# A change to a kernel

A Trainium2 kernel in Tile. Each change is traced through the code before it is run; then its result is given, and at the end why.

## The inputs

From the reference program:

~~~python
D_MODEL = 1024
BATCH = 1
SEQ = 1024
DEPTH = 2
CTX_LEN = 256
GRID_W = 64
D_GROUP = D_MODEL // 4
HG_HEADS = 4
HG_DK = D_GROUP // HG_HEADS
HG_DV = D_GROUP // HG_HEADS
HG_CHUNK = 16
RET_HEADS = 4
RET_DK = D_GROUP // RET_HEADS
RET_DV = D_GROUP // RET_HEADS
RET_CHUNK = 64
ROPE_BASE = 10000.0
GDN_HEADS = 4
GDN_DK = D_GROUP // GDN_HEADS
GDN_DV = D_GROUP // GDN_HEADS
GDN_CHUNK = 64
CONV_K = 3
S5_GROUP = 16
S5_GROUPS = D_GROUP // S5_GROUP
S5_STATE = 64
D_FF = 4 * D_MODEL
N_MOD = 6
EPS = 1e-6
LB_FLOOR = 1e-30
IN_SIZES = (D_GROUP, D_GROUP, D_GROUP, 2 * D_GROUP,
            D_GROUP, D_GROUP, D_GROUP, D_GROUP,
            3 * D_GROUP, D_GROUP, 2 * GDN_HEADS, 2 * GDN_HEADS,
            D_GROUP)
D_IN = sum(IN_SIZES)
kernel_name = 'hybrid_parallel_heads_dit_block'
F32 = jnp.float32
_first_inputs = setup_inputs
_narrow_inputs = setup_inputs
~~~

The reference program's inputs, by name, type and shape:

~~~text
x: float32 [1, 1024, 1024]
c: float32 [1, 1024]
ctx: float32 [1, 256, 1024]
c_ctx: float32 [1024]
mod_w: float32 [2, 1024, 6144]
mod_b: float32 [2, 6144]
norm1_g: float32 [2, 1024]
norm2_g: float32 [2, 1024]
w_in: float32 [2, 1024, 3600]
hgrn_lb_logits: float32 [2, 2, 256]
hgrn_norm_g: float32 [2, 64]
ret_decay_logit: float32 [2, 2, 4]
gdn_conv_w: float32 [2, 3, 3, 768]
gdn_a_log: float32 [2, 2, 4]
gdn_dt_bias: float32 [2, 2, 4]
gdn_norm_g: float32 [2, 64]
s5_lam_re: float32 [2, 2, 16, 64]
s5_lam_im: float32 [2, 2, 16, 64]
s5_log_dt: float32 [2, 2, 16]
s5_b_re: float32 [2, 16, 64, 16]
s5_b_im: float32 [2, 16, 64, 16]
s5_c_re: float32 [2, 16, 16, 64]
s5_c_im: float32 [2, 16, 16, 64]
s5_d: float32 [2, 256]
s5_glu_w: float32 [2, 256, 256]
s5_glu_b: float32 [2, 256]
w_out: float32 [2, 1024, 1024]
mlp_w1: float32 [2, 1024, 4096]
mlp_w2: float32 [2, 4096, 1024]
final_norm_g: float32 [1024]
~~~

## The kernel

This version passes the check below. Parts that the changes do not touch are left out, as marked.

~~~python
import math
import numpy as np
import concourse.bass as bass
import concourse.tile as tile
from concourse import mybir
F32 = mybir.dt.float32
F32R = mybir.dt.float32r
AF = mybir.ActivationFunctionType
ALU = mybir.AluOpType
MULT, ADD, SUB = ALU.mult, ALU.add, ALU.subtract
L, D, T, TC, TL = 2, 1024, 1280, 256, 1024
EPS = 1e-6
def host_consts():
# ... lines 14 to 16 left out
    c['ident'] = np.eye(128, dtype=f)
# ... lines 18 to 46 left out
def mx(k, name):
    tag, bufs = k.mxt
    return k.psum.tile([128, 512], F32, name=name, tag=tag, bufs=bufs)
def mc(k, name):
    return k.psum.tile([128, 512], F32, name=name, tag='mc', bufs=k.nmc)
def sums(k, p, weight, x):
    for i in range(4):
        q = slice(32 * i, 32 * i + 32)
        m = k.nc.tensor.matmul(p[q], weight, x[:, i * 128:i * 128 + 128], start=True, stop=True, tile_position=(0, 32 * i))
    return m
def gnorm(k, l, o, gtile, seg, eps, gv, kt, eq=None):
    nc = k.nc
    t0 = seg * 256
    tp = k.tp
    gate = tp.tile([128, 2, 256], F32, name='gn_gate', tag='gn_gate', bufs=2)
    nc.sync.dma_start(gate, k.z[l][gtile:gtile + 2, :, t0:t0 + 256].rearrange('k p t -> p k t'))
    sq = tp.tile([128, 512], F32, name='gn_sq', tag='gn_sq', bufs=1)
    nc.scalar.activation(sq.rearrange('p (k t) -> p k t', k=2), o, AF.Square)
    p2 = mx(k, 'gn_ss')
    k.pace('gn', sums(k, p2[:, 0:128], k.c['heads'], sq))
    sm = tp.tile([128, 128], F32, name='gn_sm', tag='gn_sm', bufs=1)
    nc.scalar.activation(sm, p2[:, 0:128], AF.Copy)
    nc.tensor.transpose(p2[:, 128:256], sm, k.c['ident'])
    ss = p2[:, 128:256].rearrange('p (c m) -> p c m', m=32)[:, :, 0:2]
    ms = tp.tile([128, 8], F32, name='gn_ms', tag='gn_ms', bufs=2)
    mv = ms.rearrange('p (c y) -> p c y', y=2)
    if eq is None:
        nc.vector.tensor_scalar(mv, ss, 1.0 / 64, float(eps), op0=MULT, op1=ADD)
    else:
        nc.vector.scalar_tensor_tensor(mv, ss, 1.0 / 64, eq[:, seg], op0=MULT, op1=ADD)
    r = tp.tile([128, 8], F32, name='gn_r', tag='gn_r', bufs=2)
    nc.gpsimd.tensor_tensor(r, ms, k.mhalf[:, :8], op=ALU.pow)
    th = tp.tile([128, 2, 256], F32, name='gn_th', tag='gn_sq', bufs=1)
# ... lines 80 to 88 stand in the diff
            m = nc.tensor.matmul(p3[:, tl, pr * 128:pr * 128 + 128], k.c['sel8'][:, tl * 2 + pr], rt, start=True, stop=True)
    k.pace('gn', m)
    nc.vector.tensor_tensor(o, o, p3, op=MULT)
    nc.vector.scalar_tensor_tensor(o, o, 0.5 if gv is None else gv, gate, op0=MULT, op1=MULT)
    nc.sync.dma_start(k.a[l][kt:kt + 2, :, t0:t0 + 256].rearrange('k p t -> p k t'), o)
def piped(gens):
    live = []
    for g in gens:
        live = [g] + live
        live = [x for x in live if next(x, live) is not live]
        yield
    while live:
        live = [x for x in live if next(x, live) is not live]
        yield
def pipe(gens):
    for _ in piped(gens):
        pass
def bwd_next(c, nctx, n):
    if c < nctx:
        return c + 1 if c + 1 < nctx else None
    return c + 1 if c + 1 < n else 0
def bwd_order(nctx, n):
    return list(range(nctx - 1, -1, -1)) + list(range(n - 1, nctx - 1, -1))
Y2 = (slice(0, 64), slice(64, 128))
XY = ((0, 0), (1, 1), (0, 1), (1, 0))
def hgrn(k, l, need_ctx):
    nc = k.nc
    tp = k.tp
    SB = tp.tile([128, 10, 2, 64], F32, name='hg_S', tag='hg_S')
    CD = tp.tile([128, 2, 2, 10], F32, name='hg_cd', tag='hg_cd')
# ... lines 119 to 124 left out
    def products(key, query, other=0):
# ... lines 126 to 128 left out
        for y in range(2):
            nc.scalar.activation(z[Y2[y], y].rearrange('p (b two s) -> p b two s', two=two, s=s), query[Y2[y]], AF.Copy)
        ps = mx(k, 'hg_pa')
# ... lines 132 to 138 left out
    def stage1(sg):
# ... lines 140 to 154 left out
        if full:
# ... lines 156 to 166 left out
            A = tp.tile([128, 8, 2, 64], F32, name='hg_A', tag='hg_A', bufs=1)
# ... lines 168 to 171 left out
        for li, s in enumerate((1, 2, 4, 8, 16, 32, 64)):
            nb = 256 // s
            if full:
                kp = tp.tile([128, 512], F32, name='hg_kp', tag='hg_kp', bufs=2)
                nc.scalar.activation(kp.rearrange('p (b two s) -> p b two s', two=2, s=s), pick(KK, s, 0, 512, 0), AF.Copy)
# ... lines 177 to 179 left out
                else:
                    for x in range(2):
                        nc.scalar.activation(A[Y2[x], :, 1 - x], ps[Y2[x]], AF.Copy)
                        nc.vector.tensor_copy(A[Y2[x], :, x], AD[Y2[x]])
# ... lines 184 to 188 left out
            sh = [128, nb, s]
            nc.gpsimd.tensor_tensor(kv4[:, 0, :, 0, :], kv4[:, 0, :, 0, :], bc(tv[:, 0, :, 1:2], sh), op=MULT)
            nc.gpsimd.tensor_tensor(kv4[:, 1, :, 1, :], kv4[:, 1, :, 1, :], bc(tv[:, 1, :, 0:1], sh), op=MULT)
            if full:
                qv4 = Q.rearrange('p d (b two s) -> p d b two s', two=2, s=s)
                nc.vector.tensor_tensor(qv4[:, 0, :, 1, :], qv4[:, 0, :, 1, :], bc(tv[:, 0, :, 0:1], sh), op=MULT)
                nc.vector.tensor_tensor(qv4[:, 1, :, 0, :], qv4[:, 1, :, 0, :], bc(tv[:, 1, :, 1:2], sh), op=MULT)
# ... lines 196 to 199 left out
        for c in range(2):
            ps = mx(k, 'hg_pt')
            for h2 in range(2):
                for d in range(2):
                    m = nc.tensor.transpose(ps[:, (h2 * 2 + d) * 128:(h2 * 2 + d) * 128 + 128],
                                            KK[:, d, h2 * 256 + c * 128:h2 * 256 + c * 128 + 128], k.c['ident'])
            k.pace('ht', m)
            kt = tp.tile([128, 2, 2, 2, 64], F32, name='hg_kt', tag='hg_kt', bufs=2)
            nc.scalar.activation(kt.rearrange('p k d y e -> p (k d y e)'), ps, AF.Copy)
            kts.append(kt)
        yield
        ps = mx(k, 'hg_pk')
# ... lines 212 to 220 left out
        nc.scalar.activation(SB[:, sg * 2:sg * 2 + 2].rearrange('p c k v -> p (c k v)'), ps[:, 256:512], AF.Copy)
# ... lines 222 to 234 left out
        ps = mx(k, 'hg_po')
        for h2 in range(2):
            for c in range(2):
                a = h2 * 256 + c * 128
                first = sg + c == 0
                for y in range(2):
                    h = 2 * h2 + y
                    m = nc.tensor.matmul(ps[Y2[y], a:a + 128], V[:, c, h * 64:h * 64 + 64],
                                         A[:, (h2 * 2 + c) * 2 + y].rearrange('p x i -> p (x i)'), start=True, stop=first)
# ... lines 244 to 249 left out
        nc.scalar.activation(OQ[:, 0].rearrange('p k t -> p (k t)'), ps, AF.Copy)
# ... lines 251 to 258 left out
    def stage3(sg):
        O, Qb = OQs[sg][:, 0], OQs[sg][:, 1]
        ps = mx(k, 'hg_po').rearrange('p (k t) -> p k t', k=2)
# ... lines 262 to 280 left out
    yield from piped([stage3(sg) for sg in range(4, 0, -1)])
# ... lines 282 to 286 left out
def ret(k, l, need_ctx):
# ... lines 288 to 295 left out
        V = k.tp.tile([128, 2, 256], F32, name='rt_v', tag='rt_v', bufs=2)
        nc.sync.dma_start(V, k.zr[l][2 * sg:2 * sg + 2].rearrange('n p c -> p n c'))
        return V
    def rope(row, t0):
        x = k.tp.tile([128, 2, 256], F32, name='rt_x', tag='rt_x', bufs=3)
# ... lines 301 to 313 left out
    def stage1(sg):
# ... lines 315 to 319 left out
        ps = mx(k, 'rt_pt')
        for c in range(2):
            for tl in range(2):
                m = nc.tensor.transpose(ps[:, c * 256 + tl * 128:c * 256 + tl * 128 + 128],
                                        kr[:, tl, c * 128:c * 128 + 128], k.c['ident'])
        k.pace('rt', m)
        kt = k.tp.tile([128, 2, 2, 256], F32, name='rt_kt', tag='rt_kt', bufs=1)
        for d in range(2):
            nc.vector.tensor_tensor(kt[:, d].rearrange('p c (h e) -> p c h e', h=4),
                                    ps.rearrange('p (c h e) -> p c h e', c=2, h=4),
                                    bc(k.rkd[:, d, None, :, None], [128, 2, 4, 64]), op=MULT)
        yield
        ps = mx(k, 'rt_pk')
        pv = ps.rearrange('p (c k d v) -> p c k d v', c=2, k=2, d=2)
        for c in range(2):
            for d in range(2):
                for h in range(4):
                    m = nc.tensor.matmul(pv[64 * (h % 2):64 * (h % 2) + 64, c, h // 2, d],
                                         kt[:, d, c, h * 64:h * 64 + 64],
                                         V[:, c, h * 64:h * 64 + 64], start=True, stop=True)
        k.pace('rk', m)
        nc.scalar.activation(S[:, sg * 2:sg * 2 + 2].rearrange('p c k d v -> p (c k d v)'), ps, AF.Copy)
        for c in (2 * sg, 2 * sg + 1):
            chain(c, c - 1 if c else None, 0)
        if sg == 0:
            for c in (1, 0):
                chain(c, bwd_next(c, 2, 10), 1)
    def chain(c, p, d):
        if p is None:
            return
        for tl in range(2):
            nc.vector.scalar_tensor_tensor(S[:, c, tl, d], S[:, p, tl, d], k.rcd[:, l, d, tl:tl + 1],
                                           S[:, c, tl, d], op0=MULT, op1=ADD)
    def stage2(sg):
        V = values(sg)
        kr = k.tp.tile([128, 2, 256], F32, name='rt_kr', tag='rt_kr', bufs=2)
        nc.sync.dma_start(kr.rearrange('p k t -> p (k t)'), k.kr[l][sg])
        q = rope(8, sg * 256)
        QD = k.tp.tile([128, 2, 2, 256], F32, name='rt_qd', tag='rt_qd', bufs=1)
        A = k.tp.tile([128, 2, 2, 2, 128], F32, name='rt_A', tag='rt_A', bufs=1)
        yield
        for y in range(2):
            nc.scalar.activation(QZ[Y2[y], y], q[Y2[y]].rearrange('p k t -> p (k t)'), AF.Copy)
        for d in range(2):
            nc.gpsimd.tensor_tensor(QD[:, d].rearrange('p k (c i) -> p k c i', c=2),
                                    q.rearrange('p k (c i) -> p k c i', c=2),
                                    bc(k.rqd[:, d, :, None, :], [128, 2, 2, 128]), op=MULT)
        for c in range(2):
            pa = mx(k, 'rt_pa').rearrange('p (k y i) -> p k y i', k=2, y=2)
            for h2 in range(2):
                a = h2 * 256 + c * 128
                m = nc.tensor.matmul(pa[:, h2], kr[:, h2, c * 128:c * 128 + 128], QZ[:, :, a:a + 128], start=True, stop=True)
            k.pace('ra', m)
            nc.vector.tensor_tensor(A[:, c], pa, k.rdm, op=MULT)
        yield
        ps = mx(k, 'rt_po')
        for h2 in range(2):
            for c in range(2):
                cc = sg * 2 + c
                o = ps[:, h2 * 256 + c * 128:h2 * 256 + c * 128 + 128]
                prev = [(d, p) for d, p in ((0, cc - 1 if cc else None), (1, bwd_next(cc, 2, 10))) if p is not None]
                for y in range(2):
                    h = 2 * h2 + y
                    m = nc.tensor.matmul(o[Y2[y]], V[:, c, h * 64:h * 64 + 64], A[:, c, h2, y], start=True, stop=not prev)
                for d, p in prev:
                    for r in Y2:
                        m = nc.tensor.matmul(o[r], S[r, p, h2, d], QD[r, d, h2, c * 128:c * 128 + 128],
                                             start=False, stop=(d, p) == prev[-1])
        k.pace('ro', m)
        o = k.tp.tile([128, 2, 256], F32, name='rt_o', tag='rt_o', bufs=2)
        nc.scalar.activation(o.rearrange('p k t -> p (k t)'), ps, AF.Copy)
        yield from gnorm(k, l, o, 12, sg, 64 * EPS, None, 2)
    yield from piped([stage1(sg) for sg in range(NS)])
    for c in range(9, 1, -1):
        chain(c, bwd_next(c, 2, 10), 1)
    yield from piped([stage2(sg) for sg in range(0 if need_ctx else 1, NS)])
# ... lines 396 to 436 left out
def ret_tables(k, l):
    nc = k.nc
    c = {}
    for n in ('relp', 'relm', 'qidx', 'kidx'):
        a = k.I[n]
        c[n] = k.tp.tile(list(a.shape), F32, name='c_' + n, tag=dict(relp='rt_xs', relm='rt_x', qidx='rt_x').get(n, 'rp_' + n),
# ... lines 443 to 509 left out
def chunk_of(st, d):
    if d == 0:
        return st
    return 3 - st if st < 4 else 23 - st
def gdn_conv(k, l, need_ctx, kq, vp):
    nc = k.nc
    cv = lambda nm, i: (vp if i == 'v' else kq).tile([128, T], F32, name=nm, tag='gd_cv', bufs=k.nv[1] if i == 'v' else k.ncv)
    gs = lambda nm, sh: k.gs.tile(sh, F32, name=nm, tag=nm, bufs=1)
# ... lines 518 to 532 left out
    def conv(nm, tl):
# ... lines 534 to 538 left out
        nc.scalar.activation(y[:, t0:], x[:, t0:], AF.Copy, scale=w(1, 1))
# ... lines 540 to 562 left out
    def tokens(nm, tl, y):
        t = cv('gd_x', nm)
        for c0 in (0, 4, 8):
            n = min(4, 10 - c0) * 128
            pt = mx(k, 'gd_pt')
            for c in range(0, n, 128):
                nc.tensor.transpose(pt[:, c:c + 128], y[:, c0 * 128 + c:c0 * 128 + c + 128], k.c['ident'])
            nc.scalar.activation(t[:, c0 * 128:c0 * 128 + n], pt[:, :n], AF.Copy)
# ... lines 571 to 577 left out
    for tl in range(2):
        _, ky, sq = conv('k', tl)
        pk = mx(k, 'gd_ss')
# ... lines 581 to 589 left out
        pk = mx(k, 'gd_ss')
# ... lines 591 to 594 left out
        for c0 in range(0, 20, 4):
            ps = mx(k, 'gd_kk')
# ... lines 597 to 605 left out
            if na == 2:
                nc.scalar.activation(t[:, :, 1], v[:, :, 1], AF.Copy)
# ... lines 608 to 614 left out
def gdn_stats(k, l):
    nc = k.nc
    g = k.g
    gs = lambda nm, sh: k.gs.tile(sh, F32, name=nm, tag=nm, bufs=1)
    tmp = lambda nm, sh, tag=None: k.tp.tile(sh, F32, name=nm, tag=tag or nm, bufs=1)
# ... lines 620 to 660 left out
    pg = mx(k, 'gd_g')
# ... lines 662 to 673 left out
    pt = mx(k, 'gd_gt')
    nc.tensor.transpose(pt[:80, :128], Gc.rearrange('p d c h -> p (d c h)'), k.c['ident'])
    gt = tmp('gd_gt', [80, 128], 'gd_ab')
    nc.scalar.activation(gt, pt[:80, :128], AF.Copy)
# ... lines 678 to 685 left out
def gdn_main(k, l, need_ctx, fp):
    nc = k.nc
    g = k.g
    tile_ = lambda nm, sh, bufs: k.tp.tile(sh, F32, name=nm, tag=nm, bufs=bufs)
    ln = lambda nm: fp.tile([128, 32, 32], F32, name=nm, tag='gd_ln', bufs=k.nln)
    early = lambda nm, sh, bufs: fp.tile(sh, F32, name=nm, tag=nm, bufs=bufs)
# ... lines 692 to 694 left out
    sc = lambda a, st: bc(a[:, st].rearrange('p h d -> p (h d)')[:, :, None], [128, 4, 64])
    Sst = []
    def front(b0):
# ... lines 698 to 705 left out
        if full:
            A, QD = w['A'], w['QD'] = quad('gd_A', k.gA), quad('gd_QD', k.gQ)
            tiles += [(A, k.kk[l][:, :, 1]), (QD, k.kv[l][:, :, 3])]
# ... lines 709 to 718 left out
        for d in range(2):
            E = Es[d]
            ef = E.rearrange('p n h c -> p (n h c)')
            if full:
                ge = early('gd_ge', half, 1)
                nc.scalar.activation(ge.rearrange('p n h c -> p (n h c)'), ef, AF.Exp)
                nc.gpsimd.tensor_tensor(QD[:, d], QD[:, d], ge, op=MULT)
# ... lines 726 to 730 left out
            if full:
                nc.vector.tensor_tensor(A[:, d], A[:, d], bc(k.c['gmask'][:, d, None, None], half), op=MULT)
                nc.gpsimd.tensor_tensor(A[:, d], A[:, d], E, op=MULT)
# ... lines 734 to 745 left out
        for j in range(1, 31):
            sh = [nl, 31 - j, j]
            u = tmp[:nl, :(31 - j) * j].rearrange('p (r c) -> p r c', c=j)
            eng.tensor_tensor(u, bc(TL[:nl, j + 1:, j:j + 1], sh), bc(TL[:nl, j:j + 1, :j], sh), op=MULT)
# ... lines 750 to 767 left out
    def back(w):
        M, TT, XX = w['M'], w['TT'], w['XX']
        Yn = k.tp.tile([128, 2, BS, 2, 32], F32, name='gd_Yn', tag='gd_Yn', bufs=1)
        pY = mx(k, 'gd_py')
        v = pY.rearrange('p (d s h c) -> p d s h c', s=4, h=2, d=2)
        for s in range(BS):
            for h2 in range(2):
                for d in range(2):
                    for y in range(2):
                        lo, hi = slice(64 * y, 64 * y + 32), slice(64 * y + 32, 64 * y + 64)
                        rhs = TT[hi, 0, s, h2, 32:64] if d == 0 else XX[hi, s, h2]
                        nc.tensor.matmul(v[lo, d, s, h2], M[hi, d, s, h2, 0:32], rhs, start=True, stop=True)
        for y in range(2):
            lo = slice(64 * y, 64 * y + 32)
            nc.scalar.activation(Yn[lo].rearrange('p d s h c -> p (d s h c)'), pY[lo], AF.Copy)
        pZ = mx(k, 'gd_pz')
        v = pZ.rearrange('p (d s h c) -> p d s h c', s=4, h=2, d=2)
        for s in range(BS):
            for h2 in range(2):
                for d in range(2):
                    for y in range(2):
                        lo, hi = slice(64 * y, 64 * y + 32), slice(64 * y + 32, 64 * y + 64)
# ... lines 790 to 792 left out
                        else:
                            nc.tensor.matmul(v[hi, d, s, h2], yn, TT[lo, 1, s, h2, 0:32], start=True, stop=True)
        for y in range(2):
            lo, hi = slice(64 * y, 64 * y + 32), slice(64 * y + 32, 64 * y + 64)
            nc.scalar.activation(TT[lo, 0, :, :, 32:64], v[lo, 0], AF.Copy)
            nc.scalar.activation(TT[hi, 1, :, :, 0:32], v[hi, 1], AF.Copy)
    def step(st, i, w):
        full = need_ctx or st >= 4
# ... lines 801 to 803 left out
        for d in range(2):
            nc.sync.dma_start(KV[:, d].rearrange('p a h c -> p (a h c)'),
                              k.kv[l][chunk_of(st, d), :, 0:3].rearrange('p a h c -> p (a h c)'))
        hv = lambda a: KV[:, :, a].rearrange('p d h c -> p h d c')
        s3 = lambda a: bc(a[:, st][:, :, :, None], [128, 2, 2, 64])
        S = Sst[-1] if st else None
        Vs = tile_('gd_Vs', [128, 2, 2, 64], k.nvs)
        nc.vector.tensor_tensor(Vs, hv(1), s3(s1), op=MULT)
        if st < 19:
            kd = tile_('gd_kd', [128, 2, 2, 64], 2)
            nc.gpsimd.tensor_tensor(kd, hv(0), s3(ekd), op=MULT)
        if st:
            p1 = mc(k, 'gd_p1')[:, 0:256].rearrange('p (h d c) -> p h d c', h=2, d=2)
# ... lines 817 to 822 left out
            for h2 in range(2):
                for d in range(2):
                    nc.vector.scalar_tensor_tensor(pre[:, h2, d], p1[:, h2, d], eg1[:, st, h2, d:d + 1], Vs[:, h2, d],
# ... lines 826 to 828 left out
        p2 = mc(k, 'gd_p2')
        u = p2[:, 0:256].rearrange('p (h d c) -> p h d c', h=2, d=2)
# ... lines 831 to 836 left out
        nc.vector.tensor_tensor(hd(Vn), hd(u), sc(s2, st), op=MULT)
        if st == 0:
            nc.vector.tensor_scalar(Vn.rearrange('p h d c -> p (h d c)'), Vn.rearrange('p h d c -> p (h d c)'), -1.0, None, op0=MULT)
        if st < 19:
            v3 = p2[:, 256:512].rearrange('p (h d c) -> p h d c', h=2, d=2)
# ... lines 842 to 847 left out
            if st:
                Sc = tile_('gd_Sc', [128, 2, 2, 64], 1)
                nc.gpsimd.tensor_tensor(hd(Sc), hd(S), sc(ctot, st), op=MULT)
# ... lines 851 to 853 left out
            Sst.append(Sn)
        if full:
            QD = w['QD']
            po = mc(k, 'gd_po')
            v = po[:, 0:256].rearrange('p (h d c) -> p h d c', h=2, d=2)
            for h2 in range(2):
                for d in range(2):
                    if st:
                        for r in Y2:
                            nc.tensor.matmul(v[r, h2, d], S[r, h2, d], QD[r, d, at[d], h2], start=True, stop=False)
                    for r in Y2:
                        m = nc.tensor.matmul(v[r, h2, d], Vn[r, h2, d], w['A'][r, d, at[d], h2], start=(st == 0), stop=True)
            k.pace('go', m)
            OE = tile_('gd_OE', [128, 2, 2, 64], 2)
            nc.scalar.activation(OE.rearrange('p h d c -> p (h d c)'), po[:, 0:256], AF.Copy)
            for d in range(2):
                c0 = chunk_of(st, d) * 64
                nc.sync.dma_start(k.og[l][d, :, :, c0:c0 + 64].rearrange('h p c -> p h c'), OE[:, :, d])
    n = 20 // BS
    fr = {0: front(0), 1: front(BS)}
    back(fr[0])
    for b in range(n):
        if b + 2 < n:
            fr[b + 2] = front((b + 2) * BS)
        for i in range(BS):
            if i == k.backat and b + 1 < n:
                back(fr[b + 1])
            with k.tc.high_priority(offset=k.chainprio):
                step(b * BS + i, i, fr[b])
            yield
# ... lines 884 to 890 stand in the diff
        yield from gnorm(k, l, o[0], 20, sg, None, k.gdg[:, l:l + 1], 4, eq=k.g['eq'])
    yield from piped([out(sg) for sg in range(0 if need_ctx else 1, 5)])
def host_params_s5(inp):
    o = {}
    g = lambda n: np.asarray(inp[n])
    dup = lambda a: np.concatenate([a, a], 0)
    gp = lambda a: dup(a.transpose(3, 0, 1, 2))
    dt = np.broadcast_to(g('s5_log_dt')[..., None], (2, 2, 16, 64))
    o['s5base'] = np.stack([gp(g('s5_lam_re')), gp(g('s5_lam_im')), gp(dt)], 1)
    b = [dup(g(n).transpose(2, 0, 1, 3)) for n in ('s5_b_re', 's5_b_im')]
    c = [dup(g(n).transpose(3, 0, 1, 2)) for n in ('s5_c_re', 's5_c_im')]
    o['s5bc'] = np.stack(b + c, 1)
    o['s5gb'] = g('s5_glu_b').reshape(2, 2, 128).transpose(2, 0, 1)
    d = np.zeros((2, 64, 2, 8), np.float32)
    d[:, :16] = g('s5_d').reshape(2, 8, 2, 16).transpose(2, 3, 0, 1)
    o['s5d'] = d.reshape(128, 2, 8)
    o['s5glu'] = g('s5_glu_w').reshape(2, 2, 128, 256).transpose(2, 0, 1, 3)
    return {k: np.ascontiguousarray(v) for k, v in o.items()}
def s5_params(k):
    nc = k.nc
    p = k.cpool
    V = nc.vector
    tt = lambda o, a, b, op: V.tensor_tensor(o, a, b, op=op)
    base = k.tp.tile([128, 3, 64], F32, name='sb_base', tag='sb_base', bufs=1)
    nc.sync.dma_start(base, k.I['s5base'].rearrange('p a l d g -> p a (l d g)'))
    lr, lim, ldt = (base[:, i] for i in range(3))
    n_ = [0]
    def tmp():
        n_[0] += 1
        return k.tp.tile([128, 64], F32, name=f'sb{n_[0]}', tag=f'sb{n_[0]}', bufs=1)
# ... lines 921 to 986 left out
    for n in (1, 2, 4):
        sh = [128, 64, n]
        ar, ai = bc(PR[:, :, n:n + 1], sh), bc(PI[:, :, n:n + 1], sh)
# ... lines 990 to 1024 left out
    k.s5 = dict(fr=fr, fi=fi)
    for n, t in (('r8', mag), ('uc', c), ('us', s)):
        o = k.s5[n] = p.tile([128, 32], F32, name='s5' + n)
# ... lines 1028 to 1033 left out
    k.s5.update(d=d, hb=hb)
# ... lines 1035 to 1040 left out
def s5_tables(k, l):
    nc = k.nc
    G, V = nc.gpsimd, nc.vector
    s = k.s5
    tile_ = lambda nm, sh, tag=None, bufs=1: k.tp.tile(sh, F32, name=nm, tag=tag or nm, bufs=bufs)
    for qi in range(4):
# ... lines 1047 to 1063 left out
        sh = [128, 4, 16]
        for d in range(2):
            f_r, f_i = bc(fr[:, d, :, None], sh), bc(fi[:, d, :, None], sh)
# ... lines 1067 to 1073 left out
        nc.scalar.activation(fl(B2[Y2[0]]), fl(BR[Y2[0]]), AF.Copy)
        nc.scalar.activation(fl(B2[Y2[1]]), fl(BI[Y2[1]]), AF.Copy, scale=-1.0)
        pts = []
        for d in range(2):
# ... lines 1078 to 1080 left out
            sh = [128, 4, 8, 16]
            V.tensor_tensor(ee, bc(pw(XP[:, 0]), sh), bc(BR[:, d, :, None, :], sh), op=MULT)
            G.tensor_tensor(et, bc(pw(XP[:, 1]), sh), bc(BI[:, d, :, None, :], sh), op=MULT)
            V.tensor_tensor(ee, ee, et, op=ADD)
            ps = mx(k, 's5_pe')
            for g in range(4):
                nc.tensor.transpose(ps[:, g * 128:g * 128 + 128], ee[:, g].rearrange('p s c -> p (s c)'), k.c['ident'])
            nc.scalar.activation(EIN[:, d].rearrange('p g c -> p (g c)'), ps, AF.Copy)
            pw = lambda a: (rev(a[:, d], 2) if d == 0 else a[:, d])[:, :, :, None]
            sh = [128, 4, 9, 16]
            ct = tile_('s5_ct', sh, 's5_et', 2)
            V.tensor_tensor(CA[:, d], bc(pw(XP[:, 0]), sh), bc(cr[:, :, None, :], sh), op=MULT)
            G.tensor_tensor(ct, bc(pw(XP[:, 1]), sh), bc(ci[:, :, None, :], sh), op=MULT)
            V.tensor_tensor(CA[:, d], CA[:, d], ct, op=ADD)
            ps = mx(k, 's5_pm')
# ... lines 1096 to 1104 left out
        for r in Y2:
# ... lines 1106 to 1108 left out
            nc.scalar.activation(MB[q, :, 0:128], f_, AF.Copy)
            nc.scalar.activation(MB[q, :, 128:240], b_[:, :, 16:128], AF.Copy)
# ... lines 1111 to 1130 left out
        while n < NB - 1:
            m = min(n, NB - 1 - n)
            sh = [128, 4, m]
            ar, ai = bc(f8(PC)[:, :, n:n + 1], sh), bc(f8(PS)[:, :, n:n + 1], sh)
# ... lines 1135 to 1145 left out
def s5(k, l, need_ctx):
    nc = k.nc
    tp = k.tp
    G, V = nc.gpsimd, nc.vector
    s = k.s5
    XG = tp.tile([128, 2, T], F32, name='s5_xg', tag='s5_xg')
    tile_ = lambda nm, sh, tag=None, bufs=1: tp.tile(sh, F32, name=nm, tag=tag or nm, bufs=bufs)
# ... lines 1153 to 1156 left out
    def blocks_of(tl):
        U = Us[tl] = tile_('s5_u', [128, 8, NB], bufs=2)
        for (t0, nn, n0) in ((0, 32, 0), (TC, 128, 32)):
            for g4 in range(2):
                raw, W = tile_('s5_in', [128, 8, 64], 's5_th', 3), tile_('s5_wi', [128, 4, 8, 16], 's5_wi', 1)
                c0 = tl * 128 + g4 * 64
                nc.sync.dma_start(raw[:nn], k.zs[l][t0:t0 + 8 * nn, c0:c0 + 64].rearrange('(n s) c -> n s c', s=8))
                nc.scalar.activation(W[:nn], raw[:nn].rearrange('n s (g c) -> n g s c', g=4), AF.Copy)
                ps = mx(k, 's5_pu')
                for g in range(4):
                    m = nc.tensor.transpose(ps[:, g * nn:g * nn + nn], W[:nn, g].rearrange('p s c -> p (s c)'),
                                            k.c['ident'][:nn, :nn])
                k.pace('su', m)
                nc.scalar.activation(U[:, g4 * 4:g4 * 4 + 4, n0:n0 + nn],
                                     ps[:, 0:4 * nn].rearrange('p (g n) -> p g n', g=4), AF.Copy)
    def quarter(qi):
# ... lines 1173 to 1184 left out
        for d in range(2):
            XX = [tile_('s5_x', [128, 2, NB], f's5_x{ri}') for ri in range(2)]
            pp = []
            for ri in range(2):
                ps = mx(k, 's5_px')
# ... lines 1190 to 1219 left out
            H = HS[d]
# ... lines 1221 to 1229 left out
        for g2 in range(2):
            ps = mx(k, 's5_py')
# ... lines 1232 to 1240 left out
            nc.scalar.activation(YYs[tl][:, g0:g0 + 2, lo:],
                                 ps[:, 0:2 * NB].rearrange('p (g n) -> p g n', g=2)[:, :, lo:], AF.Copy)
# ... lines 1243 to 1245 left out
    def finish(tl):
        YY = YYs[tl]
        for (t0, nn, n0) in segs:
            W = W_()
            for g4 in range(2):
                ps = mx(k, 's5_pw')
                for g in range(4):
                    m = nc.tensor.transpose(ps[:nn, g * 128:g * 128 + 128], YY[:, g4 * 4 + g, n0:n0 + nn], k.c['ident'])
                k.pace('sw', m)
                nc.scalar.activation(rev(W[:nn, :, g4 * 4:g4 * 4 + 4, :], 1).rearrange('p t g c -> p g t c'),
                                     ps[:nn].rearrange('p (g t c) -> p g t c', g=4, t=8), AF.Copy)
            for t4 in range(2):
                ps = mx(k, 's5_pu')
                for t in range(4):
                    m = nc.tensor.transpose(ps[:, t * nn:t * nn + nn], W[:nn, t4 * 4 + t].rearrange('p g c -> p (g c)'),
                                            k.c['ident'][:nn, :nn])
                k.pace('su', m)
                vw = lambda a: a[:, tl, t0:t0 + 8 * nn].rearrange('p (n t) -> p t n', t=8)[:, t4 * 4:t4 * 4 + 4]
                nc.scalar.activation(vw(XG), ps[:, 0:4 * nn].rearrange('p (t n) -> p t n', t=4), AF.Copy)
    blocks = ([(0, 256)] if need_ctx else []) + [(256, 512), (768, 512)]
    def gelu(tl):
        for (b0, bn) in blocks:
            x = XG[:, tl, b0:b0 + bn]
            a = tile_('s5_th', [128, 512], bufs=3)[:, :bn]
# ... lines 1270 to 1274 left out
    yield from piped([quarter(qi) for qi in range(4)])
    GW = tile_('s5_gw', [128, 2, 256], 's5_h', 2)
    nc.sync.dma_start(GW, k.I['s5glu'][:, l])
    for m in range(2):
        for (b0, bn) in blocks:
            ps = mx(k, 's5_pg')
            for kt in range(2):
                mm = nc.tensor.matmul(ps[:, :bn], GW[:, kt, m * 128:m * 128 + 128], XG[:, kt, b0:b0 + bn],
                                      start=(kt == 0), stop=(kt == 1))
            k.pace('sg', mm)
            th = tile_('s5_th', [128, 512], bufs=3)
# ... lines 1286 to 1314 left out
LAT = [(256, 512), (768, 512)]
ALL = [(0, 256)] + LAT
def split_st(k, st, shape):
    nc = k.nc
    hi = k.wp.tile(shape, F32R, name='w_hi', tag='w_hi', bufs=k.wb[1])
    lo = k.wp.tile(shape, F32R, name='w_lo', tag='w_lo', bufs=k.wb[1])
    fl = lambda a: a.rearrange({2: 'p a -> p a', 3: 'p a b -> p (a b)', 4: 'p a b c -> p (a b c)'}[len(shape)])
    nc.scalar.activation(fl(hi), fl(st), AF.Copy)
    k.wc += 1
    eng = nc.gpsimd if k.wc % k.wpool == 0 else nc.vector
    eng.tensor_tensor(fl(lo), fl(st), fl(hi).bitcast(F32), op=SUB)
    return hi, lo
def split_w(k, src, shape):
    st = k.wp.tile(shape, F32, name='w_st', tag='w_st', bufs=k.wb[0])
    k.nc.sync.dma_start(st, src)
    return split_st(k, st, shape)
# ... lines 1331 to 1336 left out
def mmt(k, name):
    k.mi += 1
    tag = k.mml[k.mi % len(k.mml)]
# ... lines 1340 to 1343 left out
def modulation(k, l, r, mp, wtag, tag='mo'):
    nc = k.nc
    MOD = k.mod[l]
    ps = k.psum.tile([128, 512], F32, name='mod_ps', tag=tag, bufs=k.nps[tag])
    q = wtag[2]
    for kt in range(8):
        for j in range(4):
            if j % q == 0:
                w = mp.tile([128, 512 * q], F32, name='w_mo', tag=wtag[0], bufs=wtag[1])
                nc.sync.dma_start(w, k.I['mod_w'][l, kt, :, r * 2048 + j * 512:r * 2048 + (j + q) * 512])
            nc.tensor.matmul(ps[32 * j:32 * j + 2], k.csil[:, kt], w[:, (j % q) * 512:(j % q) * 512 + 512],
                             start=(kt == 0), stop=(kt == 7), tile_position=(0, 32 * j))
            yield
    MR = k.sp.tile([128, 512], F32, name='mod_r', tag='pj_z', bufs=k.nz)
    nc.gpsimd.memset(MR, 0.0)
    for j in range(4):
        nc.vector.tensor_copy(MR[32 * j:32 * j + 2], ps[32 * j:32 * j + 2])
    pt = k.psum.tile([128, 512], F32, name='mod_pt', tag=tag, bufs=k.nps[tag])
    for q in range(4):
        nc.tensor.transpose(pt[:, q * 128:q * 128 + 128], MR[:, q * 128:q * 128 + 128], k.c['ident'])
    pv = pt.rearrange('p (q j s) -> p q j s', q=4, j=4)
    for s in range(2):
        o = MOD[:, s, r * 16:r * 16 + 16].rearrange('p (j q) -> p q j', j=4)
        b = k.vecs[:, l * 48 + r * 16:l * 48 + r * 16 + 16].rearrange('p (j q) -> p q j', j=4)
        nc.vector.tensor_tensor(o, pv[:, :, :, s], b, op=ADD)
    for i, nm in (((1, 96),), (), ((4, 112),))[r]:
        for s in range(2):
            a = MOD[:, s, i * 8:i * 8 + 8]
            g = k.vecs[:, nm + l * 8:nm + l * 8 + 8]
            nc.vector.scalar_tensor_tensor(a, a, 1.0, g, op0=ADD, op1=MULT)
def square(k, acc, x, kt, b0, bn):
# ... lines 1375 to 1379 left out
    sq = k.np_.tile([128, 512], F32, name='nr_sq', tag='t2', bufs=k.nt2)[:, :bn]
    nc.scalar.activation(sq, x, AF.Square)
    eng = nc.gpsimd if kt in k.sqp else nc.vector
    eng.tensor_tensor(a, a, sq, op=ADD)
def rnorm(k, acc, b0, bn):
# ... lines 1385 to 1394 left out
    for i in range(n):
        nc.tensor.transpose(rb[:, i * 128:i * 128 + 128], bc(r[:, i:i + 1], [128, 128]), k.c['ident'])
    return rb
def norm_mod(k, X, acc, l, part, b0, bn, H):
    nc = k.nc
    s = 1 if b0 == 0 else 0
    sl = slice(b0, b0 + bn)
    rb = rnorm(k, acc, b0, bn)
    for kt in range(8):
        hi, lo = H[kt]
        u = k.np_.tile([128, 512], F32, name='nm_u', tag='t2', bufs=k.nt2)[:, :bn]
        a = k.mod[l][:, s, (part + 1) * 8 + kt:(part + 1) * 8 + kt + 1]
        b = k.mod[l][:, s, part * 8 + kt:part * 8 + kt + 1]
        nc.vector.scalar_tensor_tensor(u, X(kt)[:, sl], a, rb[:, :bn], op0=MULT, op1=MULT)
        if kt in k.nlp:
            nc.scalar.activation(u, u, AF.Identity, bias=b)
            nc.scalar.activation(hi[:, sl], u, AF.Copy)
            nc.gpsimd.tensor_tensor(lo[:, sl], u, hi[:, sl].bitcast(F32), op=SUB)
        else:
            nc.scalar.activation(hi[:, sl], u, AF.Identity, bias=b)
            nc.vector.scalar_tensor_tensor(lo[:, sl], u, b, hi[:, sl].bitcast(F32), op0=ADD, op1=SUB)
def evict(k, out, ps):
# ... lines 1417 to 1419 left out
    else:
        k.nc.scalar.activation(out, ps, AF.Copy)
def proj_steps(k, l, H, rows, need_ctx):
# ... lines 1423 to 1430 left out
        ps = mmt(k, 'pj_ps')
# ... lines 1432 to 1452 left out
    if rows[0] == k.rowsA[0] and 'h' not in rows[:2]:
        W = [weights(r) for r in rows[:2]]
# ... lines 1455 to 1467 left out
    with k.tc.issue_after(m.ins), k.tc.high_priority(offset=-k.lowprio):
# ... lines 1469 to 1480 left out
def within(k, gen, tp, tag):
    while True:
        k.tp, k.mxt = tp, (tag, k.nps[tag])
        try:
            next(gen)
        except StopIteration:
            return
        yield
def weave(a, b, n):
    for _ in a:
        for _ in range(n):
            next(b, None)
    run(b)
def run(gen):
    for _ in gen:
        pass
def drain(k):
    run(k.filler)
def load_a(k, l, kts, pool, nt, blocks, pair):
    nc = k.nc
    A = {kt: pair() for kt in kts}
    few = len(kts) == 2
    for kt, (b0, bn) in [(kt, b) for b in blocks for kt in kts] if few or k.bm else [(kt, b) for kt in kts for b in blocks]:
        sc = 0.25 if kt >= 6 else 1.0
        if True:
            at = pool.tile([128, 512], F32, name='at', tag='t2', bufs=nt)
            sl = slice(b0, b0 + bn)
            nc.sync.dma_start(at[:, :bn], k.a[l][kt, :, sl])
            nc.scalar.activation(A[kt][0][:, sl], at[:, :bn], AF.Copy, scale=sc)
            nc.vector.scalar_tensor_tensor(A[kt][1][:, sl], at[:, :bn], sc, A[kt][0][:, sl].bitcast(F32),
                                           op0=MULT, op1=SUB)
    return A
def w_out(k, l, A, blocks, start, done, few=False):
    nc = k.nc
    kts = sorted(A)
    W = {}
    def weights(m):
        for c in [[i for i in kts if i // 4 == j] for j in sorted({i // 4 for i in kts})]:
            hi, lo = split_w(k, k.I['w_o'][l, m, :, c[0]:c[-1] + 1], [128, len(c), 128])
            W.update({(m, kt): (hi[:, j], lo[:, j]) for j, kt in enumerate(c)})
    def product(m, b0, bn):
        s = 1 if b0 == 0 else 0
        x = start(m, b0, bn)
        ps = mmt(k, 'wo_ps')
        sl = slice(b0, b0 + bn)
        yield from mm3(k, ps[:, :bn], [W[m, kt] + (A[kt][0][:, sl], A[kt][1][:, sl]) for kt in kts])
# ... lines 1527 to 1529 left out
    if few:
        a, n = kts[0], len(kts)
        for m in range(0, 8, 2):
            st = k.wp.tile([128, 2, n, 128], F32, name='w_st', tag='w_st', bufs=k.wb[0])
            for i in range(2):
                nc.sync.dma_start(st[:, i], k.I['w_o'][l, m + i, :, a:a + n])
            hi, lo = split_st(k, st, [128, 2, n, 128])
            W.update({(m + i, a + j): (hi[:, i, j], lo[:, i, j]) for i in range(2) for j in range(n)})
        for b0, bn in blocks:
# ... lines 1539 to 1541 left out
    for m in range(8):
        weights(m)
        for b0, bn in blocks:
            yield from product(m, b0, bn)
def mlp(k, l, H, X, blocks, final):
    nc = k.nc
    def up_w(f):
        W = [split_w(k, k.I['w_1'][l, f, :, 4 * i:4 * i + 4], [128, 4, 128]) for i in range(2)]
        return W, [k.xp.tile([128, T], F32R, name='hid', tag='hid', bufs=k.nhid) for _ in range(2)]
    def up(W, hid, b0, bn):
        hi, lo = hid
        sl = slice(b0, b0 + bn)
        ps = mmt(k, 'up_ps')
        run(mm3(k, ps[:, :bn], [(W[kt // 4][0][:, kt % 4], W[kt // 4][1][:, kt % 4], H[kt][0][:, sl], H[kt][1][:, sl])
                                for kt in range(8)]))
        r = k.xp.tile([128, 512], F32, name='up_r', tag='t2', bufs=k.nt2)
        q = k.xp.tile([128, 512], F32, name='up_q', tag='t2', bufs=k.nt2)
        nc.scalar.activation(r[:, :bn], ps[:, :bn], AF.Relu)
        nc.gpsimd.tensor_tensor(q[:, :bn], r[:, :bn], r[:, :bn], op=MULT)
        nc.scalar.activation(hi[:, sl], q[:, :bn], AF.Copy)
        nc.vector.tensor_tensor(lo[:, sl], q[:, :bn], hi[:, sl].bitcast(F32), op=SUB)
    def w2(f):
        return [split_w(k, k.I['w_2'][l, f, :, 512 * i:512 * i + 512], [128, 512]) for i in range(2)]
    def down(hs, ws, m, b0, bn):
        s = 1 if b0 == 0 else 0
        sl = slice(b0, b0 + bn)
        ps = mmt(k, 'dn_ps')
        c = slice((m % 4) * 128, (m % 4) * 128 + 128)
        run(mm3(k, ps[:, :bn], [(w[m // 4][0][:, c], w[m // 4][1][:, c], h[0][:, sl], h[1][:, sl])
                                for h, w in zip(hs, ws)]))
        g = k.mod[l][:, s, 40 + m:41 + m]
        nc.vector.scalar_tensor_tensor(X(m)[:, sl], ps[:, :bn], g, X(m)[:, sl], op0=MULT, op1=ADD)
    prev = None
    for f in range(0, 32, 2):
        if f == 0:
            us = [up_w(i) for i in range(2)]
            for b in blocks:
                for u in us:
                    up(*u, *b)
        else:
            us = []
            for i in range(2):
                us.append(up_w(f + i))
                for b in blocks:
                    up(*us[i], *b)
        hs = [u[1] for u in us]
        if prev is not None:
            ws = [w2(i) for i in (f - 2, f - 1)]
            for m in range(8):
                next(k.filler, None)
                for b in blocks:
# ... lines 1593 to 1596 left out
    for b in blocks:
# ... lines 1598 to 1601 left out
def program(k):
    from contextlib import ExitStack
    nc, tc = k.nc, k.tc
    with ExitStack() as es:
        pool = lambda st, name, **kw: st.enter_context(tc.tile_pool(name=name, bufs=1, **kw))
        near = lambda st, name, **kw: pool(st, name, reuse_waits='tile', **kw)
# ... lines 1608 to 1611 left out
        dt = lambda n, sh: {l: k.dp.tile(sh, F32, name=f'{n}{l}') for l in range(2)}
# ... lines 1613 to 1626 left out
        k.mml = DENSE
# ... lines 1628 to 1631 left out
        load_const(k, 'ident')
# ... lines 1633 to 1641 left out
        hs = ExitStack()
        k.wp = near(es, 'wp', side='right')
        with ExitStack() as st:
            k.np_ = pool(st, 'n0')
            xt = [k.np_.tile([128, T], F32, name=f'x0{i}') for i in range(8)]
            acc = k.np_.tile([128, T], F32, name='nr_acc')
            with ExitStack() as st2:
                k.tp = near(st2, 'su', side='right')
                gdn_params(k)
                s5_params(k)
            for b in ALL:
                if b == ALL[k.xat]:
                    run(modulation(k, 0, 0, k.np_, ('w_mo', 6, 2)))
# ... lines 1655 to 1657 left out
            k.hp = near(hs, 'hp', side='right')
            H = [hpair(k) for _ in range(8)]
            for b in ALL:
                norm_mod(k, lambda kt: xt[kt], acc, 0, 0, *b, H)
        for n in ('hmask', 'heads', 'gtri', 'gmask', 'sel8', 'dmask', 'lmask'):
            load_const(k, n)
        hi = lambda: tc.high_priority(offset=k.hiprio)
        for l in range(2):
            need = l == 0
            blocks = ALL if need else LAT
            xsrc = k.I['xT'] if l == 0 else xs
            k.mml = ('mm',)
            k.g = {}
            k.rows_done.clear()
            k.wpool, k.ecm = k.balance[0]
            k.filler = proj_steps(k, l, H, k.rowsA, need)
            drain(k)
            k.filler = proj_steps(k, l, H, k.rowsB, need)
            with ExitStack() as st:
                gv, gc, su, tb = (near(st, f'{n}{l}') for n in ('gv', 'gc', 'su', 'tb'))
                with hi():
                    for i, _ in enumerate(within(k, gdn_conv(k, l, need, gc, gv), su, 'mx')):
                        if i == k.statat:
                            gdn_stats(k, l)
                    if l == 0:
                        ret_params(k)
                        hg_params(k)
                    run(within(k, s5_tables(k, l), tb, 'mc'))
            with ExitStack() as st, hi():
                gs, fp = near(st, f'gs{l}'), near(st, f'gf{l}')
                run(within(k, gdn_main(k, l, need, fp), gs, 'mx'))
            drain(k)
# ... lines 1690 to 1710 stand in the diff
                        return x
                    run(w_out(k, l, A, blocks, start, lambda m, b0, bn, x: nc.sync.dma_start(xs[m, :, b0:b0 + bn], x)))
            k.hp = near(hs, f'hp{l}', side='right')
            k.mml = DENSE
            with ExitStack() as st:
                k.xp = k.np_ = near(st, f'ml{l}')
                t0 = blocks[0][0]
                Xt = [k.xp.tile([128, T], F32, name=f'x{i}') for i in range(8)]
# ... lines 1719 to 1725 stand in the diff
                new_acc = lambda: k.xp.tile([128, T], F32, name='nr_acc', tag='hid', bufs=k.nhid)
                acc = [new_acc()]
                H = [hpair(k) for _ in range(8)]
                def done(m, b0, bn, x):
                    square(k, acc[0], x, m, b0, bn)
                    if m == 7:
                        norm_mod(k, X, acc[0], l, 3, b0, bn, H)
                run(w_out(k, l, A, blocks, part, done, True))
                if l == 0 and k.nmod < 5:
                    k.mml = DENSE2
                    k.filler = (x for r in range(k.nmod - 2, 3) for x in modulation(k, 1, r, k.xp, ('w_mo', 2, 1)))
                H2 = [hpair(k) for _ in range(8)] if l == 0 else None
                def final(m, b0, bn):
                    k.mml = DENSE
                    if (m, b0) == (0, t0):
                        acc[0] = new_acc()
                    sl = slice(b0, b0 + bn)
                    if m is not None:
                        square(k, acc[0], Xt[m][:, sl], m, b0, bn)
                        return
                    if l == 0:
                        norm_mod(k, X, acc[0], 1, 0, b0, bn, H2)
                        return
                    rb = rnorm(k, acc[0], b0, bn)
                    for kt in range(8):
                        u = k.np_.tile([128, 512], F32, name='nm_u', tag='t2', bufs=k.nt2)
                        nc.vector.scalar_tensor_tensor(u, Xt[kt][:, sl], k.vecs[:, 128 + kt:129 + kt], rb,
                                                       op0=MULT, op1=MULT)
                        nc.sync.dma_start(k.O[kt, :, b0 - TC:b0 - TC + bn], u)
                mlp(k, l, H, X, blocks, final)
                if l == 0:
                    for kt in range(8):
                        nc.sync.dma_start(xs[kt], Xt[kt])
                H = H2
        hs.close()
DENSE = ('mm', 'mx', 'mc', 'mo', 'mm', 'mx', 'mc', 'mx')
DENSE2 = ('mm', 'mx', 'mc', 'mm', 'mx', 'mc', 'mx')
def tune(k):
    k.nps = dict(mm=2, mx=3, mc=2, mo=1)
    k.nmc = 2
    k.nmod = 3
    k.xat = 0
    k.bm = False
    k.gA, k.gM, k.gT, k.gQ = 3, 3, 2, 3
    k.nln, k.nvs = 3, 1
    k.psolve = ()
# ... lines 1772 to 1778 stand in the diff
    k.npace = {}
    k.lowprio = 8000
# ... lines 1781 to 1787 stand in the diff
    k.nhid = 6
    k.ncv, k.ntk, k.statat = 4, 1, 3
    k.nv = (2, 2)
def host_inputs(inputs):
    o = {}
    for f in (host_consts, host_consts_gdn):
        o.update(f())
    for f in (host_params, host_params_gdn, host_params_s5, host_dense):
        o.update(f(inputs))
    return o
def kernel(**inputs):
    import concourse.bacc as _bacc
    from concourse.bass_utils import run_bass_kernel_spmd as _run
    nc = _bacc.Bacc("TRN2", target_bir_lowering=False, num_devices=1)
    arrays, k = {}, K()
    k.I, k.c = {}, {}
    for name, a in host_inputs(inputs).items():
        arrays['in_' + name] = a
        k.I[name] = nc.dram_tensor('in_' + name, a.shape, F32, kind="ExternalInput").ap()
    k.O = nc.dram_tensor('out_0', (8, 128, TL), F32, kind="ExternalOutput").ap()
    with tile.TileContext(nc, schedule_with_timeline_sim=True) as tc:
        k.nc, k.tc = nc, tc
        tune(k)
        program(k)
    r = _run(nc, [arrays], core_ids=[0])
    out = np.asarray(r.results[0]['out_0'])
    return np.ascontiguousarray(out.reshape(D, TL).T)[None]
~~~

## The check

Each version is built for the chip and then run in the instruction-level simulator with its race detector on. The run must end, and the outputs must be finite and agree with the reference within bounds. A version can fail by a data race, a semaphore race, a deadlock, NaN or inf, wrong values, a read of memory that it has not written, or a refusal by the build. The simulator fills memory that was never written with NaN and refuses most reads of bytes that still belong to an earlier tile. Tile gives a tile its slot at its first write; tiles of one tag take their slots in the order in which the code first writes them, while other ready work may be reordered; a deadlock over slots is found when the kernel is built.

## Change 1, to the kernel above

~~~diff
--- before.py
+++ after.py
@@ -80,9 +80,10 @@
     nc.scalar.activation(th, gate, AF.Tanh, scale=0.5)
     nc.vector.scalar_tensor_tensor(gate, th, 1.0, gate, op0=ADD, op1=MULT)
     yield
-    nc.tensor.transpose(p2[:8, 256:384], r, k.c['ident'])
+    p4 = mx(k, 'gn_rt')
+    nc.tensor.transpose(p4[:8, :128], r, k.c['ident'])
     rt = tp.tile([8, 128], F32, name='gn_rt', tag='gn_rt', bufs=1)
-    nc.scalar.activation(rt, p2[:8, 256:384], AF.Copy)
+    nc.scalar.activation(rt, p4[:8, :128], AF.Copy)
     p3 = mx(k, 'gn_rb').rearrange('p (k t) -> p k t', k=2)
     for pr in range(2):
         for tl in range(2):
@@ -884,7 +885,7 @@
 def gdn_out(k, l, need_ctx):
     nc = k.nc
     def out(sg):
-        o = [k.tp.tile([128, 2, 256], F32, name='gd_o', tag='s5_th', bufs=3) for d in range(2)]
+        o = [k.tp.tile([128, 2, 256], F32, name='gd_o', tag='rt_x', bufs=3) for d in range(2)]
         for d in range(2):
             nc.sync.dma_start(o[d], k.og[l][d, :, :, sg * 256:sg * 256 + 256].rearrange('h p t -> p h t'))
         nc.vector.tensor_tensor(o[0], o[0], o[1], op=ADD)
@@ -1690,21 +1691,21 @@
             hs.close()
             hs = ExitStack()
             k.wpool, k.ecm = k.balance[1]
-            with ExitStack() as sr, hi():
-                with ExitStack() as sl:
-                    tp = near(sl, f's5{l}')
-                    with ExitStack() as sh:
-                        hg = within(k, hgrn(k, l, need), near(sh, f'hg{l}', side='right'), 'mx')
-                        if l == 0:
-                            for i, r in ((0, 1), (0, 2), (1, 0), (1, 1), (1, 2))[:k.nmod]:
-                                run(modulation(k, i, r, k.wp, ('w_st', k.wb[0], 1)))
-                        weave(within(k, gdn_out(k, l, need), tp, 'mc'), hg, 1)
-                        weave(within(k, s5(k, l, need), tp, 'mc'), hg, k.ratio)
-                    run(within(k, ret(k, l, need), near(sr, f'rt{l}', side='right'), 'mx'))
+            with ExitStack() as sl, ExitStack() as sr, hi():
+                with ExitStack() as st:
+                    rtp = near(st, f'rt{l}')
+                    hg = within(k, hgrn(k, l, need), near(st, f'hg{l}', side='right'), 'mx')
+                    if l == 0:
+                        for i, r in ((0, 1), (0, 2), (1, 0), (1, 1), (1, 2))[:k.nmod]:
+                            run(modulation(k, i, r, k.wp, ('w_st', k.wb[0], 1)))
+                    weave(within(k, gdn_out(k, l, need), rtp, 'mc'), hg, 1)
+                    weave(within(k, ret(k, l, need), rtp, 'mc'), hg, k.ratio)
+                run(within(k, s5(k, l, need), near(sl, f's5{l}'), 'mx'))
                 with ExitStack() as sa, tc.high_priority(offset=-k.hiprio):
-                    wa = near(sa, 'wa')
+                    wa = near(sa, 'wa', side='right')
+                    k.mml = ('mm', 'mo', 'mm')
                     pair = lambda: [wa.tile([128, T], F32R, name=n, tag='h', bufs=12) for n in ('ahi', 'alo')]
-                    A = load_a(k, l, (4, 5, 0, 1, 6, 7), wa, k.nwa, blocks, pair)
+                    A = load_a(k, l, (4, 5, 2, 3, 0, 1), wa, k.nwa, blocks, pair)
                     def start(m, b0, bn):
                         x = wa.tile([128, 512], F32, name='xp', tag='t2', bufs=k.nwa)[:, :bn]
                         nc.sync.dma_start(x, xsrc[m, :, b0:b0 + bn])
@@ -1719,7 +1720,7 @@
                 X = lambda kt: Xt[kt]
                 part = lambda m, b0, bn: Xt[m][:, b0:b0 + bn]
                 pair = lambda: [k.xp.tile([128, T], F32R, name=n, tag='hid', bufs=k.nhid) for n in ('ahi', 'alo')]
-                A = load_a(k, l, (2, 3), k.xp, k.nt2, blocks, pair)
+                A = load_a(k, l, (6, 7), k.xp, k.nt2, blocks, pair)
                 for b0, bn in blocks:
                     for kt in range(8):
                         nc.sync.dma_start(Xt[kt][:, b0:b0 + bn], xs[kt, :, b0:b0 + bn])
@@ -1772,7 +1773,7 @@
     k.hiprio = 6000
     k.convfirst = False
     k.cut = 8
-    k.ratio = 3
+    k.ratio = 4
     k.backat = 0
     k.rowsA = [16, 14, 17, 15, 18, 19, 'h']
     k.rowsB = ['r', 10, 11, 8, 9, 12, 13, 2, 3, 4, 5, 0, 1, 20, 21, 6, 7, 's']
@@ -1781,7 +1782,7 @@
     k.chainprio = 2000
     k.wb = (3, 4)
     k.nt2 = 5
-    k.sqp, k.nva, k.nlp = (1, 4), (0, 2, 4, 6), (1, 3, 4, 5, 7); k.nlp = (2,4,6)
+    k.sqp, k.nva, k.nlp = (1, 4), (0, 2, 4, 6), (1, 3, 4, 5, 7)
     k.nz = 3
     k.nwa = 8
     k.balance = ((1, 4), (3, 4))
~~~

### Trace

1. Hunks in order.
 - gnorm: the transpose of `r` moves from `p2[:8, 256:384]` to a new PSUM tile `p4`, in the tag of the caller's `k.mxt`.
 - gdn_out: the `gd_o` tiles move from tag `s5_th` to `rt_x`, still three buffers of 2048 bytes.
 - program: `ret` is woven with `hgrn` under `mc` in the left pool `rtp`; `s5` runs afterwards under `mx`. `wa` goes to the right side, `k.mml` becomes `('mm', 'mo', 'mm')`, and the first output product takes kt 0 to 5.
 - load_a in the MLP part: kt (6, 7) instead of (2, 3).
 - tune: `ratio` 3 to 4, and `nlp` loses its override.

2. gnorm. `r` is [128, 8], so its transpose is [8, 128] and fits `p4[:8, :128]`. Every read of `p2` (`sm`, then `ss` into `ms`) now comes before the yield. In gdn_out, `piped` gives the order p2(0), p2(1), p4(0), p3(0), p2(2) over two `mc` slots. p4(0) needs p2(0) released, whose readers are earlier; p3(0) needs p2(1) or p4(0) released, both read earlier, p4(0) by the copy into `rt`; p2(2) needs the other of these or p3(0) released, all read earlier. This use of `mc` makes progress.

3. gd_o in `rt_x`. out(0) writes o0 and o1; the add releases o1. out(1) takes the third slot and o1's slot. out(0) then stores its o0 before out(2) begins. Three slots are enough, and `weave` exhausts gdn_out before `ret` starts, so the rope tiles follow in the tag. No circular wait arises here.

4. The split of kt. hgrn's destination is in left-out lines; ret writes `k.a` at 2, gdn at 4. The loader gives `sc` 0.25 to `kt >= 6` in both calls, and `few` reads `w_o[..., 6:8]`, matching A's keys. The first call sorts to 0..5, grouped [0, 1, 2, 3] and [4, 5]; no weight tile exceeds four blocks. The twelve `h` buffers hold six pairs. Each kt is used exactly once.

5. Is `ret` safe with two PSUM slots? Before, it ran with `('mx', 3)`; now `within(k, ret(...), rtp, 'mc')` sets `('mc', 2)`, since `k.nps` has `mc=2`.
 For stage1: `rt_pt(n)` is read into `kt` before the yield, then `rt_pk(n-1)` takes its place. Its `kt` has bufs=1 and is read by the later part: kt(1) is written while kt(0) is still to be read by pk(0). pt(1) holds one slot, pk(0) takes the other, runs, and releases kt(0). Two slots serve stage1.

6. For stage2, `piped` does `live = [g] + live`, so the newest generator advances first. The parts are:
 - part 1: loads, rope and the declarations of `QD` and `A`;
 - part 2: `QZ`, `QD`, two `rt_pa` tiles and both halves of `A`;
 - part 3: `rt_po`, the copy to `o`, and the first half of gnorm;
 - part 4: the rest of gnorm.
 Trips for l = 0:
 - sg 0 enters: part 1(0).
 - sg 1 enters: part 1(1), part 2(0): pa(0, c0), pa(0, c1), then A(0) is filled. Both pa tiles are released once the Vector multiplies have read them.
 - sg 2 enters: part 1(2), part 2(1), part 3(0). The order of first writes in the tag is pa(1, c0), pa(1, c1), po(0).

7. Who releases what in that third trip? `A` is declared `tag='rt_A', bufs=1`. A(0) is still needed: part 3(0) contains `nc.tensor.matmul(o[Y2[y]], V[:, c, ...], A[:, c, h2, y], ...)`. The multiply `nc.vector.tensor_tensor(A[:, c], pa, k.rdm, op=MULT)` for sg 1 is A(1)'s first write, and therefore waits for the release of A(0), which comes after the po(0) matmuls.
 Those multiplies are the only readers of pa(1, c0) and pa(1, c1), so both pa tiles keep their `mc` slots. The po(0) matmul needs a slot of `mc`, and both are occupied. The chain is:
 po(0) waits for pa(1, c0); pa(1, c0) waits for the A(1) write; the A(1) write waits for A(0); A(0) waits for po(0).

8. Could scheduling escape it? po(0) would have to be written before pa(1, c1), but tiles of one tag are first written in code order, and part 2(1) precedes part 3(0). Earlier `mc` tiles cannot help: the tag has only two slots, and the two pa tiles precede po(0). hgrn uses `mx` and neither supplies nor takes an `mc` slot. Priority changes do not enlarge the tag. With the earlier `mx` count of three, pa(1, c0), pa(1, c1) and po(0) occupy exactly three slots and po(0) frees A(0), which agrees with the passing version.
 `QD` with bufs=1 has the same backward wait, QD(1) after the po(0) matmuls; it blocks GpSimd work but is not needed for the cycle.

9. Remaining places. s5 gains a PSUM slot under `mx`. In each output product one `mmt` tile is consumed before the next product begins, as far as printed; mmt's body is partly left out. The `nlp` tiles take the branch of Identity, Copy and a GpSimd subtract, all on SBUF operands; the Trainium skill's PSUM page bars GpSimd only from PSUM. The right side opens `wa` after `hg` closes and closes it before `hp`, so the nesting holds. The SBUF total cannot be formed, because many declarations in hgrn and s5 are left out.

10. Ranking: the cycle among `mc`, `rt_A` and the po(0) matmuls is certain on every schedule and arises already at layer 0, third trip of stage2. The other hunks show no fault in the printed lines. The forecast is a slot deadlock, found when the kernel is built.

Verdict before the run: it deadlocks (chance of passing: 5 in 100).

### Result

The version deadlocked.

~~~text
DeadlockException: Deadlock detected!
Tile gn_gate_9773 (needed by I-9774, InstDMACopy from kernel.py::62) is waiting for a slot of tag 'gn_gate' (without tag= or offset=, a tile's tag is its name) of pool 'rt0' (bufs=2); all of that tag's slots are held by gn_gate_9609, gn_gate_9685.
Tile rt_v_9560 (needed by I-9561, InstDMACopy from kernel.py::298) is waiting for a slot of tag 'rt_v' (without tag= or offset=, a tile's tag is its name) of pool 'rt0' (bufs=2); all of that tag's slots are held by rt_v_9512, rt_v_9530.
Tile rt_x_9720 (needed by I-9723, InstDMACopy from kernel.py::305) is waiting for a slot of tag 'rt_x' (without tag= or offset=, a tile's tag is its name) of pool 'rt0' (bufs=3); all of that tag's slots are held by rt_x_9534, rt_x_9564, rt_x_9632.
Tile rt_qd_9546 (needed by I-9580, InstTensorTensor from kernel.py::365) is waiting for a slot of tag 'rt_qd' (without tag= or offset=, a tile's tag is its name) of pool 'rt0' (bufs=1); all of that tag's slots are held by rt_qd_9528.
Tile rt_A_9547 (needed by I-9585, InstTensorTensor from kernel.py::374) is waiting for a slot of tag 'rt_A' (without tag= or offset=, a tile's tag is its name) of pool 'rt0' (bufs=1); all of that tag's slots are held by rt_A_9529.
Tile rt_po_9590 (needed by I-9591, InstMatmult from kernel.py::384) is waiting for a slot of tag 'mc' of pool 'ps' (bufs=2); all of that tag's slots are held by rt_pa_9582, rt_pa_9586.
Tile rt_kr_9718 (needed by I-9719, InstDMACopy from kernel.py::357) is waiting for a slot of tag 'rt_kr' (without tag= or offset=, a tile's tag is its name) of pool 'rt0' (bufs=2); all of that tag's slots are held by rt_kr_9562, rt_kr_9630.
Tile w_st_10966 (needed by I-10967, InstDMACopy from kernel.py::1330) is waiting for a slot of tag 'w_st' (without tag= or offset=, a tile's tag is its name) of pool 'wp' (bufs=3); all of that tag's slots are held by w_st_10879, w_st_10885, w_st_10960.
[cut]
~~~

## Trying a fix

Steps 6 to 8 found this fault: `rt_po_9590` waits on `mc` (bufs=2), held by `rt_pa_9582` and `rt_pa_9586`, while `rt_A_9547` waits for `rt_A_9529`. A repair must place po(n) before the next sg's pa tiles; removing the yield between does so without SBUF. The message is cut.

~~~diff
--- before.py
+++ after.py
@@ -373,5 +373,4 @@
             k.pace('ra', m)
             nc.vector.tensor_tensor(A[:, c], pa, k.rdm, op=MULT)
-        yield
         ps = mx(k, 'rt_po')
         for h2 in range(2):
~~~

Each sg now writes pa, pa, po and gn_ss in one part, so po(0) needs only the readers of A(0), and A(1) and QD(1) come after po(0) in the code. Two gn_gate, gn_r and rt_o buffers still cover the one remaining overlap, and no pool grows. The stage loses a yield, which shifts its weaving with hgrn. The SBUF total around hgrn, s5 and wa, and faults in left-out lines, remain the main risk. Chance of passing: 80 in 100.

The patched version passed the check.

The run confirms that joining the pa and po parts of `stage2` cures the fault for the check; the patched version was not run on a chip. It gives up the yield that put the next sg's pa tiles before po. Three phrases of the try are false. "must place po(n)" overstates: cutting A(1)'s wait for A(0) breaks the chain too. "needs only the readers of A(0)": po(0) waits for pa's readers, which write A(0). "shifts its weaving with hgrn" is the third: `weave` ends with `run(b)`, so `hg` is already exhausted.

## Why change 1 failed

The rule that decides the case is stated in the check, and the message agrees with it: first writes within a tag follow code order, so a later tile of a tag cannot overtake an earlier one to free what that one's reader needs. In the passing kernel the third `mx` slot protected these lines, since two `rt_pa` tiles and one `rt_po` fit in three slots.

On a chip. The build stops while the instructions are being ordered, so no program exists and nothing reaches a chip.

The trace in hindsight. Step 7 decided it, with step 6 supplying the order pa, pa, po; the pool name `rt0` confirms layer 0.

One loose phrase stands in step 5: "then `rt_pk(n-1)` takes its place". For n = 1, `kt` has `bufs=1`, so pt(1) keeps its slot until pk(0) has been computed, and pk(0) takes the other slot. The same step says so later, and its conclusion holds on the printed lines. It rests partly on left-out lines at the start of `stage1`.

Step 1's "`ret` is woven with `hgrn`" does not hold in effect. `weave` ends with `run(b)`, so the first `weave`, with `gdn_out`, already exhausts `hg`. `ret` is then generated with nothing left to weave in, and `ratio` changes nothing. The slot cycle does not depend on this.

Step 8's claim that `QD` is not needed for the cycle follows from the code, but no run tested it separately, and the patched version removes that backward wait as well. Step 4's destination of hgrn and step 9's `mmt` body and SBUF total rest on left-out lines. The pass of the patched version settles those doubts for the check.

To carry over. When pipelined stages move to a tag with fewer slots, list the tiles in first-write order over the overlapping stages. Check whether a holder's release needs a slot of another full tag that is freed only after a later tile of the first tag has been written.
